# A change to a kernel

A Trainium2 kernel in raw Bass. Each change is traced through the code before it is run; then its result is given, and at the end why.

## The inputs

From the reference program:

~~~python
D_MODEL = 1024
BATCH = 1
SEQ = 256
DEPTH = 2
N_META = 16
D_RNN = D_MODEL
LRU_HEADS = 16
LRU_HEAD_DIM = D_RNN // LRU_HEADS
CONV_A = 4
LRU_C = 8.0
D_CONV = D_MODEL
CONV_B = 3
N_GROUPS = 4
EXPERTS_PER_GROUP = 8
N_EXPERTS = N_GROUPS * EXPERTS_PER_GROUP
TOP_K = 2
D_EXPERT = D_MODEL // 2
BLK = 128
N_MIXERS = 2
N_A_LAYERS = (DEPTH + 1) // 2
N_B_LAYERS = DEPTH // 2
ALPHA = (2.0 * DEPTH) ** 0.25
BETA = (8.0 * DEPTH) ** -0.25
LN_EPS = 1e-5
SSM_GROUP = 16
N_GROUPS_2 = D_MODEL // SSM_GROUP
SSM_STATE = 64
DT_MIN = 1e-3
DT_MAX = 1e-1
N_HEADS = 8
QK_NOPE = 128
QK_ROPE = 64
V_HEAD = 128
Q_LORA = 384
KV_LORA = 256
ROPE_THETA = 10000.0
Q_BLOCK = 128
SM_SCALE = (QK_NOPE + QK_ROPE) ** -0.5
NEG_INF = -1e30
D_FF = 4 * D_MODEL
N_A_LAYERS_2 = DEPTH // 2
N_B_LAYERS_2 = DEPTH - N_A_LAYERS_2
DN_ALPHA = (2 * DEPTH) ** 0.25
DN_BETA = (8 * DEPTH) ** -0.25
RMS_EPS = 1e-6
_drawn_inputs = setup_inputs
def setup_inputs(seed=0):
    out = dict(first_inputs(seed))
    for name, value in second_inputs(seed + 1).items():
        if name != "x":
            out[name + "_2"] = value
    return out
def setup_inputs(seed=0):
    import zlib
    import numpy as np
    out = dict(_drawn_inputs(seed))
    spreads = {}
    factors = {'lru_conv_b': 3.752,
     'lru_b_a': 8.0,
     'lru_b_i': 8.0,
     'moe_b_group': 8.0,
     'moe_b_expert': 7.02,
     'ssm_lam_re_2': 64.0,
     'ssm_lam_im_2': 45.768,
     'ssm_log_dt_2': 46.848,
     'ssm_b_re_2': 63.936,
     'ssm_b_im_2': 64.0,
     'ssm_c_re_2': 64.0,
     'ssm_c_im_2': 64.0,
     'kv_norm_g_2': 8.0,
     'q_norm_g_2': 8.0}
    for name, (base, spread) in spreads.items():
        noise = np.random.default_rng([zlib.crc32(name.encode()), seed]).standard_normal(out[name].shape)
        drawn = base * np.exp(spread * noise) if base else spread * noise
        out[name] = __import__('jax').numpy.asarray(drawn.astype(out[name].dtype))
    for name, factor in factors.items():
        out[name] = (out[name] * factor).astype(out[name].dtype)
    return out
~~~

## The kernel

This version passes the check below. Parts that the changes do not touch are left out, as marked.

~~~python
from contextlib import ExitStack
import math
import numpy as np
import concourse.bass as bass
from concourse import mybir
F32 = mybir.dt.float32
I32 = mybir.dt.int32
U32 = mybir.dt.uint32
ALU = mybir.AluOpType
ACT = mybir.ActivationFunctionType
AX = mybir.AxisListType
P = 128
D = 1024
DC = D // P
NMETA = 16
# ... lines 16 to 21 left out
NG, EPG = 4, 8
NE = NG * EPG
DE = D // 2
CAP = 32
ROUND_ROWS = NE * CAP
MAX_ROUNDS = -(-T // CAP)
# ... lines 28 to 34 left out
HEADS, NOPE, ROPE, VH = 8, 128, 64, 128
QL, KVL = 384, 256
SM_SCALE = (NOPE + ROPE) ** -0.5
# ... lines 38 to 45 left out
def first_and_second_block(nc, a, out):
    xs_dram = nc.dram_tensor("expert_rows_in", [MAX_ROUNDS * ROUND_ROWS, D], F32).ap()
    ys_dram = nc.dram_tensor("expert_rows_out", [MAX_ROUNDS * ROUND_ROWS, D], F32).ap()
    rot_dram = nc.dram_tensor("s5_rotations", [4, P, SLOT], F32).ap()
    ctx = ExitStack()
    with ctx:
        def sb(name, shape, dt=F32):
            return ctx.enter_context(nc.sbuf_tensor(name, shape, dt))
        ln_blocks = {"mix0": [0, 1, 2], "ffn0": [0, 1, 2], "mix1": [1, 2], "ffn1": [1, 2],
                     "s5": [1, 2], "mlp0": [1, 2], "mla": [1, 2], "mlp1": [1, 2]}
        ln_order = list(ln_blocks)
        shared, base = {}, {}
        def share(kind, counts):
            total = 0
            for name, n in counts:
                shared[name], base[name] = kind, total
                total += n
        for kind in ("var", "sd", "normed"):
            share(kind, [(f"{n}_{kind}", len(b)) for n, b in ln_blocks.items()])
        for kind in ("turned", "hT"):
            share(kind, [(f"x_{kind}", 6)] + [(f"{n}_{kind}", 2 * len(b)) for n, b in ln_blocks.items()])
        share("mixed", [(f"{n}_mixed", len(b)) for n, b in ln_blocks.items() if not n.startswith("ffn")])
        share("piece", [(f"{n}_piece", 7 if n.startswith("mlp") else 1) for n in ln_blocks if not n.startswith("ffn")])
# ... lines 69 to 80 stand in the diff
                                                 "maps_ready", "angles")])
        share("act_constants", [("lam_exp", 1), ("p_dt", 1), ("p_tanh", 1), ("p_sin", 4), ("s5_ncre", 1), ("a_tab", 3),
                                ("latent_rms", 2), ("ckvT", 1), ("cqT_a", 2), ("cqT", 1)])
        share("pe_constants", [("par_turned", 1), ("s5_coef_turned", 1), ("s5_bb_turned", 1), ("ckv_turned", 1),
                               ("cq_turned", 1), ("qr_turned", 2), ("kr_turned", 1)])
        share("evacuated", [("lru_evac", 16), ("sc_cg_out", 8), ("s5_g", 8), ("glu_sig", 8)])
        share("left_ready", [("lru_z", 8), ("sc_z", 8), ("s5_y", 8), ("glu_done", 8), ("oT", 8)])
        share("gated", [("lru_conv", 8), ("sc_gated", 8), ("s5_rotated", ST)])
        share("projected", [("lru_proj", 16), ("sc_cg", 8), ("glu_proj", 8)])
        share("projected_2", [("lru_gated", 8), ("sc_v", 8), ("s5_bu", ST), ("scores", 2 * HEADS)])
        share("projected_3", [("sc_bg", 8), ("s5_summed", ST), ("weighed", HEADS)])
        sems = {}
        def S(name):
            name = shared.get(name, name)
            if name not in sems:
                sems[name] = nc.alloc_semaphore(name)
            return sems[name]
        def nth(name, count):
            return S(name), base.get(name, 0) + count
# ... lines 100 to 103 left out
        tmp_a = sb("tmp_a", [P, D])
        rowb = sb("rowb", [P, D])
# ... lines 106 to 108 left out
        before = sb("before", [P, P])
        par = sb("par", [P, DC, 12])
        w_route = sb("w_route", [P, 2, DC, NG + NE])
        b_route = sb("b_route", [1, 2, NG + NE])
        iota_e = sb("iota_e", [P, NE])
# ... lines 114 to 119 left out
        gates = sb("gates", [P, 3, 2])
# ... lines 121 to 126 left out
        tmps = [tmp_a[:, :], multi[:, 2048:3072]]
        gain_bc, bias_bc = multi[:, 0:1024], multi[:, 1024:2048]
        xs_in = [multi[:, 256 * b:256 * b + 256] for b in range(2)]
        xT = [multi[:, 512 + 256 * b:768 + 256 * b].rearrange("p (k s) -> p k s", k=DC) for b in range(2)]
# ... lines 131 to 133 left out
        y_out = [multi[:, 1792 + 256 * b:2048 + 256 * b] for b in range(2)]
# ... lines 135 to 143 left out
        for i, (n, c0) in enumerate((("lru_x0", D), ("lru_x1", D + 512), ("lru_y0", 0), ("lru_y1", 512))):
            add(n, cols(lw, c0, 512), ("lru_proj", 4 * i + 4))
        def add_rows(prefix, w, pieces, stage, blocks):
            for j in range(pieces):
                over = (f"{stage}_mixed", blocks) if j == pieces - 1 else (f"{stage}_piece", j + 1)
# ... lines 149 to 164 left out
        def add_mlp(layer):
            for j in range(8):
                add(f"ff1_{layer}_{j}", cols(a["w_ff1_2"][layer], 512 * j, 512), (f"ff_proj{layer}", 4 * j + 4))
            add_rows(f"ff2_{layer}_", a["w_ff2_2"][layer], 8, f"mlp{layer}", 2)
        add_mlp(0)
        add("kv_a", cols(a["kv_w_a_2"], 0, KVL + ROPE), ("latent", 2))
# ... lines 171 to 181 left out
        for name, _, over in plan:
            if name.startswith("experts"):
# ... lines 184 to 193 left out
                turns = [t + NE // 2 for t in turns]
                for b in range(2):
                    for kind, s in order[b]:
                        holder[s] = (("down" if kind == "down" else "gate_up") + name[-1], NE - 1 + b)
# ... lines 198 to 203 left out
        def slot_wait(eng, name):
            eng.wait_ge(loaded[place[name]], 16 * (turn[name] + 1))
        def slot_view(name, k, n):
            return ring[:, place[name], 0:k * n].rearrange("p (k n) -> p k n", k=k)
        def region(start, *shape):
            n = 1
            for x in shape:
                n *= x
            v = work[:, start:start + n]
            if len(shape) == 2:
                return v.rearrange("p (a b) -> p a b", a=shape[0])
            if len(shape) == 3:
                return v.rearrange("p (a b c) -> p a b c", a=shape[0], b=shape[1])
            return v
# ... lines 218 to 228 left out
        sc_cv = [region(520 + 260 * b, TC) for b in range(2)]
        sc_a = region(1040, SEQ)
        sc_z = region(1300, DC, SEQ)
        early_rows = [region(1024 * i, 1024) for i in range(2)]
# ... lines 233 to 238 stand in the diff
        s5_t2 = region(10260, 1024)
        rot_k = region(10260, 4, SEQ)
        iota_t = region(11284, SEQ)
        s5_y = region(0, DC, SEQ)
# ... lines 243 to 248 left out
        s5_q1 = [t[:, 512 * b:512 * b + 512].rearrange("p (a n) -> p a n", a=2)
                 for t in (work[:, 9216:10240], rowb) for b in range(2)]
# ... lines 251 to 260 left out
        ckv = region(9472, 2, KVL + ROPE)
        cq = region(10112, 2, QL)
        ckvT = region(10880, KVL // P, SEQ)
        cqT = region(11392, QL // P, SEQ)
        cos_t = region(12160, 2, ROPE // 2)
        sin_t = region(12224, 2, ROPE // 2)
        ang = region(12288, 2, ROPE // 2)
        angk = region(12352, 2, ROPE // 2)
        qr_in = region(12416, HEADS, ROPE)
        qr_rot = region(12928, HEADS, ROPE)
        kr_rot = region(13440, 2, ROPE)
        prob = [region(13568 + 256 * b, SEQ) for b in range(2)] + [region(12416 + 256 * b, SEQ) for b in range(2)]
        probT = [region(14080 + 256 * b, 2, P) for b in range(2)]
        sq_sum = region(14592, 64)
        rope_u = region(14656, 512)
        pos_i = sb("pos_i", [P, 2], I32)
        pos_f = sb("pos_f", [P, 2])
        inv_f = region(15168, ROPE // 2)
        g_kv = region(15200, KVL)
        g_q = region(15456, QL)
        qr_rot_b = [qr_rot, qr_in]
        kr2 = region(15840, 2, 2, ROPE)
# ... lines 283 to 296 left out
        def _(sp):
            def slot_free(when):
                if when:
                    sp.wait_ge(*nth(when[0], when[1]))
            def load_experts(l, name):
                order, before_ = expert_at[name]
                w = {"gate": a["moe_w_gate"][l], "up": a["moe_w_up"][l], "down": a["moe_w_down"][l]}
                def load_pair(e, step, first):
                    for b in range(2):
                        for kind, s in order[b]:
                            src = w[kind][e + b]
                            if kind == "down":
                                src = src.rearrange("(q p) n -> p q n", p=P)
                                dst = ring[:, s, :].rearrange("p (q n) -> p q n", q=4)
                            else:
                                src = src.rearrange("(p k) n -> p (k n)", k=DC)
                                dst = ring[:, s, :]
                            if first:
                                slot_free(free_when[name][s])
                            else:
                                sp.wait_ge(*nth(("down" if kind == "down" else "gate_up") + str(l), step * 2 + (b - 1)))
                            sp.dma_start(dst, src).then_inc(loaded[s], 16)
                load_pair(0, 0, True)
                with sp.Fori(1, NE // 2) as step:
                    load_pair(step * 2, step, False)
                sp.wait_ge(*nth(f"rounds_known{l}", 1))
                rounds = sp.value_load(rounds_i[0:1, l:l + 1], min_val=1, max_val=MAX_ROUNDS)
                with sp.If(rounds > 1):
                    sp.wait_ge(*nth(f"down{l}", NE))
                    with sp.Fori(1, rounds) as r:
                        with sp.Fori(0, NE) as e:
                            n = (r - 1) * NE + e
                            sp.wait_ge(*nth(f"more_ready{l}", n + 1))
                            for kind, s in (("gate", 0), ("up", 1), ("down", 2)):
                                src = w[kind][e]
                                if kind == "down":
                                    src = src.rearrange("(q p) n -> p q n", p=P)
                                    dst = ring[:, s, :].rearrange("p (q n) -> p q n", q=4)
                                else:
                                    src = src.rearrange("(p k) n -> p (k n)", k=DC)
                                    dst = ring[:, s, :]
                                sp.dma_start(dst, src).then_inc(S(f"more_loaded{l}"), 16)
                        sp.wait_ge(*nth(f"more_used{l}", r * NE))
                        sp.sem_inc(S("more_rounds"), 1)
                sp.end_ifs()
            for b, (t0, n) in enumerate(BLOCKS):
                src = a["meta_tokens"] if b == 0 else a["x"][0, t0 - NMETA:t0 - NMETA + n, :]
                sp.dma_start(hres[0:n, b, :], src).then_inc(S(f"x_loaded{b}"), 16)
# ... lines 345 to 347 left out
            for src, n in vec:
                sp.dma_start(rowb[r:r + n, :], src).then_inc(S("vectors_loaded"), 16)
                r += n
            for i, w in enumerate((a["lru_w_a"][0], a["lru_w_i"][0])):
                for j in range(2):
                    sp.dma_start(w_gates[64 * j:64 * j + 64, i],
                                   w.rearrange("(m j) d e -> j d m e", j=2)[j]).then_inc(S("gates_loaded"), 16)
            names = [entry[0] for entry in plan]
            after_experts = {names[names.index(f"experts{l}") + 4]: l for l in range(2)}
            for name, src, _ in plan:
                if name in ("experts0", "experts1"):
# ... lines 359 to 365 stand in the diff
                    for b in range(2):
                        sp.wait_ge(*nth(f"rot_stored{b}", 16 * (int(name[-1]) + 1)))
                n = 1
                for x in src.shape[1:]:
                    n *= x
                dst = ring[:, s, 0:n]
                if len(src.shape) == 3:
                    dst = dst.rearrange("p (k n) -> p k n", k=src.shape[1])
                sp.dma_start(dst, src).then_inc(loaded[s], 16)
            for b in (1, 2):
                sp.wait_ge(*nth("mlp1_normed", b))
                t0 = BLOCKS[b][0] - NMETA
                sp.dma_start(out[0, t0:t0 + P, :], hres[:, b, :]).then_inc(S("stored"), 16)
            sp.wait_ge(*nth("stored", 32))
        @block.gpsimd
        def _(pool):
            step = [0]
            def link(ins):
                step[0] += 1
                ins.then_inc(S("pool_step"), 1)
                pool.wait_ge(*nth("pool_step", step[0]))
# ... lines 387 to 389 left out
            for l in range(2):
                pool.dma_start(w_route[:, l, :, 0:NG],
                               a["moe_w_group"][l].rearrange("(p k) n -> p k n", k=DC)).then_inc(S("route_loaded"), 16)
                pool.dma_start(w_route[:, l, :, NG:NG + NE],
                               a["moe_w_expert"][l].rearrange("(p k) n -> p k n", k=DC)).then_inc(S("route_loaded"), 16)
                pool.dma_start(b_route[0:1, l, 0:NG], a["moe_b_group"][l:l + 1, :]).then_inc(S("route_loaded"), 16)
                pool.dma_start(b_route[0:1, l, NG:NG + NE],
# ... lines 397 to 402 left out
            nc.gpsimd.iota(iota_e[:, :], pattern=[[1, NE]], base=0, channel_multiplier=0,
                           allow_small_or_imprecise_dtypes=True).then_inc(S("consts"), 1)
            nc.gpsimd.iota(marks[:, :], pattern=[[CAP, MAX_ROUNDS - 1]], base=CAP, channel_multiplier=0,
                           allow_small_or_imprecise_dtypes=True).then_inc(S("consts"), 1)
            nc.gpsimd.iota(int_p[:, 0:1], pattern=[[0, 1]], base=0, channel_multiplier=1).then_inc(S("consts"), 1)
            def broadcast_rows(n):
                g, b = ln_rows[n]
                i = ln_order.index(n)
                if i > 0:
                    prev = ln_order[i - 1]
                    pool.wait_ge(*nth(f"{prev}_normed", len(ln_blocks[prev])))
                rows_at = (gain_bc, bias_bc)
                if n.startswith("ffn"):
                    rows_at = early_rows
                else:
                    for dst, src in ((gain_bc, g), (bias_bc, b)):
                        pool.dma_start(dst[0:1, :], src).then_inc(S("rows_loaded"), 16)
                pool.wait_ge(*nth("rows_loaded", 32 * (i + 1)))
                for dst, src in zip((gain_bc, bias_bc), rows_at):
                    nc.gpsimd.partition_broadcast(dst, src[0:1, :], P).then_inc(S("rows_ready"), 1)
            def rows_of(dram, r0, n):
                return dram[bass.ds(r0, n), :]
            def load_s5():
                for i, src in enumerate((a["ssm_lam_re_2"][0], a["ssm_lam_im_2"][0])):
                    pool.dma_start(pre[0:SG, i, :], src).then_inc(S("s5_loaded"), 16)
                pool.dma_start(pre[0:SG, 2, 0:1], a["ssm_log_dt_2"][0].rearrange("(g o) -> g o", o=1)).then_inc(S("s5_loaded"), 16)
                for dst, src in ((s5_br, a["ssm_b_re_2"][0]), (s5_bi, a["ssm_b_im_2"][0])):
                    pool.dma_start(dst[0:SS, :].rearrange("p (g c) -> p g c", c=SC),
                                   src.rearrange("g p c -> p g c")).then_inc(S("s5_loaded"), 16)
                for i, src in enumerate((a["ssm_c_re_2"][0], a["ssm_c_im_2"][0])):
                    pool.dma_start(s5_c[:, i], src.rearrange("(m q) c p -> (q c) m p", q=8)).then_inc(S("s5_loaded"), 16)
                nc.gpsimd.iota(iota_t, pattern=[[1, SEQ]], base=0, channel_multiplier=0,
                               allow_small_or_imprecise_dtypes=True).then_inc(S("iota_t"), 1)
            def moe(l):
                blocks = ln_blocks[f"ffn{l}"]
                nb = len(blocks)
                def scatter(signal):
                    for i, b in enumerate(blocks):
                        n = BLOCKS[b][1]
                        for k in range(2):
                            pool.indirect_dma_start(
                                out=xs_dram, out_offset=bass.IndirectOffsetOnAxis(ap=slots_u[0:n, i, k:k + 1], axis=0),
# ... lines 445 to 448 left out
                scatter(f"scattered{l}")
                if l == 0:
                    load_s5()
                for dst, src in zip(early_rows, ln_rows[f"ffn{l}"]):
                    pool.dma_start(dst[0:1, :], src).then_inc(S("rows_loaded"), 16)
# ... lines 454 to 467 stand in the diff
                    pool.wait_ge(*nth(f"more_zero{l}", 1))
                    with pool.Fori(1, rounds) as r:
                        for c in range(ROUND_ROWS // P):
                            pool.dma_start(rows_of(xs_dram, r * ROUND_ROWS + c * P, P), rowb[:, :])\
                                .then_inc(S(f"more_zeroed{l}"), 16)
                        pool.wait_ge(*nth(f"more_zeroed{l}", r * (16 * (ROUND_ROWS // P))))
                    with pool.Fori(1, MAX_ROUNDS) as r:
                        for c in range(ROUND_ROWS // P):
                            pool.dma_start(rows_of(ys_dram, r * ROUND_ROWS + c * P, P), rowb[:, :])\
                                .then_inc(S(f"more_cleared{l}"), 16)
                        pool.wait_ge(*nth(f"more_cleared{l}", r * (16 * (ROUND_ROWS // P))))
                    scatter(f"more_scattered{l}")
                    pool.wait_ge(*nth(f"more_scattered{l}", 32 * nb))
                    with pool.Fori(1, rounds) as r:
                        with pool.Fori(0, NE) as e:
                            n = (r - 1) * NE + e
                            row0 = r * ROUND_ROWS + e * CAP
                            for q in range(1):
                                pool.dma_start(xs_in[0], rows_of(xs_dram, row0, CAP).rearrange("s (q c) -> (s q) c", q=4))\
                                    .then_inc(S(f"more_xs{l}"), 16)
# ... lines 488 to 515 stand in the diff
            for c in range(ROUND_ROWS // P):
                pool.dma_start(xs_dram[P * c:P * c + P, :], rowb[:, :]).then_inc(S("rows_zeroed"), 16)
            moe(0)
            broadcast_rows("mix1")
            for g in range(8):
# ... lines 521 to 524 left out
            broadcast_rows("s5")
# ... lines 526 to 545 left out
            broadcast_rows("mlp0")
            broadcast_rows("mla")
# ... lines 548 to 551 left out
            for dst, src, n in ((inv_f, a["inv_freq"], ROPE // 2), (g_kv, a["kv_norm_g_2"], KVL), (g_q, a["q_norm_g_2"][0], QL)):
                pool.dma_start(dst[0:1, :], src.rearrange("(o n) -> o n", o=1)).then_inc(S("attn_rows"), 16)
            pool.wait_ge(*nth("attn_rows", 48))
            for dst in (inv_f, g_kv, g_q):
                nc.gpsimd.partition_broadcast(dst, dst[0:1, :], P).then_inc(S("attn_bc"), 1)
            broadcast_rows("mlp1")
        @block.tensor
        def _(pe):
            def transposes(n, blocks, hold, src=None, width=4):
                for i, b in enumerate(blocks):
                    m = BLOCKS[b][1]
                    pe.wait_ge(*nth(hold, i + 1)) if hold else pe.wait_ge(*nth(f"x_loaded{b}", 16))
                    for h in range(2):
                        j = 2 * i + h
                        if j >= 2:
                            pe.wait_ge(*nth(f"{n}_hT", j - 1))
                        for c in range(4):
                            mm = pe.transpose(ps[:, j % 2, c * P:c * P + m], hres[0:m, b, (4 * h + c) * P:(4 * h + c + 1) * P],
                                              ident[0:m, 0:m])
                        mm.then_inc(S(f"{n}_turned"), 1)
            def project(name, c, bank, t0, n, sem_):
                w = slot_view(name, DC, 512)
                for k in range(DC):
                    mm = pe.matmul(ps[:, bank, 0:n], w[:, k, P * c:P * c + P], hT[:, k, t0:t0 + n],
                                   start=(k == 0), stop=(k == DC - 1))
                mm.then_inc(S(sem_), 1)
            def rows_out(n, blocks, pieces, left, t_off):
# ... lines 579 to 589 left out
                for p_ in range(last - 1):
                    slot_wait(pe, pieces[p_])
                    for b in blocks:
                        mm = piece(p_, b)
                    mm.then_inc(S(f"{n}_piece"), 1)
                for b in blocks:
                    slot_wait(pe, pieces[last - 1])
                    mm = piece(last - 1, b)
                    if b == blocks[-1]:
                        mm.then_inc(S(f"{n}_piece"), 1)
                    slot_wait(pe, pieces[last])
                    piece(last, b).then_inc(S(f"{n}_mixed"), 1)
            def gate_up(eng, x, b, bank, g):
                gu = ring[:, g:g + 2, :].rearrange("p u (k n) -> p k u n", k=DC)
                for k in range(DC):
                    for q in range(4):
                        mm = pe.matmul(ps[32 * q:32 * q + 32, bank, 0:256].rearrange("p (u n) -> p u n", u=2),
                                       x[:, k, :], gu[:, k, :, P * q:P * q + P], start=(k == 0), stop=(k == DC - 1))
                return mm
            def down(hT_, bank, s):
                w = ring[:, s, :].rearrange("p (k n) -> p k n", k=4)
                for k in range(4):
                    for q in range(4):
                        mm = pe.matmul(ps[32 * q:32 * q + 32, bank, 0:256], hT_[:, 32 * k:32 * k + 32],
                                       w[:, k, 256 * q:256 * q + 256], start=(k == 0), stop=(k == 3))
                return mm
            def s5_constants(k):
# ... lines 617 to 621 left out
                if k == 5:
                    pe.wait_ge(*nth("s5_bb", 1))
                    for i, src in enumerate((s5_t0, s5_t1)):
                        for h in range(2):
                            for c in range(4):
                                mm = pe.transpose(ps[:, (0, 1, 6, 7)[2 * i + h], 256 + SS * c:256 + SS * c + SS],
                                                  src[0:SS, P * (4 * h + c):P * (4 * h + c + 1)], ident[0:SS, 0:SS])
# ... lines 629 to 635 left out
            def moe(l):
                blocks = ln_blocks[f"ffn{l}"]
                transposes(f"mix{l}", blocks, f"mix{l}_normed")
                pe.wait_ge(*nth(f"mix{l}_hT", 2 * len(blocks)))
# ... lines 640 to 642 left out
                for i, b in enumerate(blocks):
# ... lines 644 to 647 left out
                    mm = pe.matmul(ps[:, 7, 36 * i:36 * i + 36], ones[0:1, :], b_route[0:1, l, :],
                                   start=False, stop=(i == len(blocks) - 1), skip_group_check=True)
                mm.then_inc(S(f"logits{l}"), 1)
                pe.wait_ge(*nth(f"choice{l}", 1))
                nb = len(blocks)
                o = rowb[:, 800:800 + 32 * nb].rearrange("p (b e) -> p b e", b=nb)
# ... lines 654 to 661 left out
                order, turns0 = expert_at[f"experts{l}"]
                def expert(n, st, b, first=False):
                    o_ = dict(order[b])
                    g, d_ = o_["gate"], o_["down"]
                    pe.wait_ge(*nth(f"xs_loaded{l}_{b}", (st + 1) * 16))
                    for h in range(2):
                        mm = pe.transpose(ps[:, b, P * h:P * h + P], xs_in[b][:, P * h:P * h + P], ident[:, :])
                    mm.then_inc(S(f"xs_turned{l}"), 1)
                    pe.wait_ge(*nth(f"xT_ready{l}", n + 1))
                    pe.wait_ge(loaded[g], (st + (turns0[g] + 1)) * 16)
                    pe.wait_ge(loaded[g + 1], (st + (turns0[g + 1] + 1)) * 16)
                    mm = gate_up(pe, xT[b], b, 2 + b, g)
                    mm.then_inc(S(f"gate_up{l}"), 1)
                    pe.wait_ge(*nth(f"hid_ready{l}", n + 1))
                    pe.transpose(ps[:, 6 + b, 0:P], hid[b], ident[:, :]).then_inc(S(f"hid_turned{l}"), 1)
                    pe.wait_ge(*nth(f"hidT_ready{l}", n + 1))
                    pe.wait_ge(loaded[d_], (st + (turns0[d_] + 1)) * 16)
                    if not first:
                        pe.wait_ge(*nth(f"y_ready{l}", n - 1))
# ... lines 681 to 689 left out
                with pe.Fori(PREP_STEPS if l == 0 else 1, NE // 2) as i:
# ... lines 691 to 693 left out
                with pe.If(rounds > 1):
                    pe.wait_ge(*nth(f"y_ready{l}", NE))
                    with pe.Fori(1, rounds) as r:
                        with pe.Fori(0, NE) as e:
                            n = (r - 1) * NE + e
                            pe.wait_ge(*nth(f"more_xs{l}", (n + 1) * 16))
                            for h in range(2):
                                mm = pe.transpose(ps[:, 0, P * h:P * h + P], xs_in[0][:, P * h:P * h + P], ident[:, :])
                            mm.then_inc(S(f"more_turned{l}"), 1)
                            pe.wait_ge(*nth(f"more_xT{l}", n + 1))
                            pe.wait_ge(*nth(f"more_loaded{l}", (n + 1) * 48))
                            gate_up(pe, xT[0], 0, 2, 0).then_inc(S(f"more_gate_up{l}"), 1)
                            pe.wait_ge(*nth(f"more_hid{l}", n + 1))
                            pe.transpose(ps[:, 6, 0:P], hid[0], ident[:, :]).then_inc(S(f"more_hid_turned{l}"), 1)
                            pe.wait_ge(*nth(f"more_hidT{l}", n + 1))
                            down(hidT[0], 4, 2).then_inc(S(f"more_used{l}"), 1)
                pe.end_ifs()
            pe.wait_ge(*nth("ident", 1))
            transposes("x", [0, 1, 2], None)
            pe.wait_ge(*nth("vectors_loaded", 16 * 7))
            for c in range(DC):
                mm = pe.transpose(ps[:, 7, 12 * c:12 * c + 12], rowb[0:12, P * c:P * c + P], ident[0:12, 0:12])
# ... lines 716 to 747 left out
            for m in range(DC):
                for i, kind in enumerate(("cg", "v", "bg")):
                    j = 3 * m + i
                    name = f"sc_{kind}{m // 4}"
# ... lines 752 to 755 left out
                    bank = 2 + 3 * (m % 2) + i
                    t0, n = (t_first, TC) if kind != "bg" else (NMETA, SEQ)
                    project(name, m % 4, bank, t0, n, f"sc_{kind}")
# ... lines 759 to 801 left out
            for m in range(DC):
                for i, kind in enumerate("vg"):
                    name = f"glu_{kind}{m // 4}"
# ... lines 805 to 815 left out
            def mlp(layer, before_):
                transposes(before_, [1, 2], f"{before_}_normed")
                pe.wait_ge(*nth(f"{before_}_hT", 4))
                for c in range(DFF // P):
                    name = f"ff1_{layer}_{c // 4}"
                    if c % 4 == 0:
                        slot_wait(pe, name)
                    if c >= 4:
                        pe.wait_ge(*nth(f"ff_relu{layer}", c - 3))
                    project(name, c % 4, 2 + c % 4, NMETA, SEQ, f"ff_proj{layer}")
                pe.wait_ge(*nth(f"ff_sq{layer}", DFF // P))
                rows_out(f"mlp{layer}", [1, 2], [f"ff2_{layer}_{j}" for j in range(8)], ff, NMETA)
# ... lines 828 to 830 left out
            for name, n, bank in (("kv_a", KVL + ROPE, 2), ("q_a", QL, 4)):
                slot_wait(pe, name)
                w = slot_view(name, DC, n)
                for b in range(2):
                    for k in range(DC):
                        mm = pe.matmul(ps[:, bank + b, 0:n], hT[:, k, NMETA + P * b:NMETA + P * b + P], w[:, k, :],
# ... lines 837 to 860 left out
            for b in range(2):
                for hh in range(2):
                    bank = (7, 0, 1, 6)[2 * b + hh]
                    for k in range(2):
                        mm = pe.matmul(ps[:, bank, :].rearrange("p (h n) -> p h n", h=4), ckvT[:, k, P * b:P * b + P],
# ... lines 866 to 879 left out
            for b in range(2):
                bank = (7, 0)[b]
                pe.wait_ge(*nth("values_out", b + 1))
                for hh in range(2):
                    w = slot_view(f"q_b{hh}", 3, 768).rearrange("p k (h n) -> p k h n", h=4)
                    for k in range(3):
                        mm = pe.matmul(ps[:, bank, 256 * hh:256 * hh + 256].rearrange("p (h n) -> p h n", h=4),
                                       cqT[:, k, P * b:P * b + P], w[:, k, :, NOPE:NOPE + ROPE],
# ... lines 888 to 940 left out
        def _(act):
            A = nc.scalar.activation
            step = [0]
            def link(ins):
                step[0] += 1
                ins.then_inc(S("act_step"), 1)
                act.wait_ge(*nth("act_step", step[0]))
# ... lines 948 to 972 left out
            def moe(l):
                blocks = ln_blocks[f"ffn{l}"]
# ... lines 975 to 982 left out
                act.wait_ge(*nth(f"scattered{l}", 32 * nb))
                act.wait_ge(*nth(f"mix{l}_normed", nb))
                def load_rows(row0, b):
                    act.dma_start(xs_in[b], xs_dram[bass.ds(row0, CAP), :].rearrange("s (q c) -> (s q) c", q=4))\
                        .then_inc(S(f"xs_loaded{l}_{b}"), 16)
                def expert(n, b):
                    act.wait_ge(*nth(f"gate_up{l}", n + 1))
# ... lines 990 to 1007 left out
                with act.If(rounds > 1):
                    with act.Fori(1, rounds) as r:
                        with act.Fori(0, NE) as e:
                            n = (r - 1) * NE + e
                            act.wait_ge(*nth(f"more_gate_up{l}", n + 1))
# ... lines 1013 to 1074 left out
            def mlp(layer, before_):
                deviations(before_)
                evac_turned(before_, [1, 2])
                for c in range(DFF // P):
                    act.wait_ge(*nth(f"ff_proj{layer}", c + 1))
                    A(ff[:, c, :], ps[:, 2 + c % 4, 0:SEQ], ACT.Relu).then_inc(S(f"ff_relu{layer}"), 1)
# ... lines 1081 to 1088 left out
            for i, (bank, n, full, dst) in enumerate(((2, KVL, KVL + ROPE, ckv), (4, QL, QL, cq))):
                for b in range(2):
                    act.wait_ge(*nth("latent", 2 * i + b + 1))
                    A(dst[:, b, :], ps[:, bank + b, 0:full], ACT.Copy).then_inc(S("latent_out"), 1)
# ... lines 1093 to 1133 left out
        def _(dve):
            V = nc.vector
            step = [0]
            def link(ins):
                step[0] += 1
                ins.then_inc(S("dve_step"), 1)
                dve.wait_ge(*nth("dve_step", step[0]))
# ... lines 1141 to 1146 left out
            def normalised(n, i, b, write):
                m = BLOCKS[b][1]
                x = tmps[i % 2][0:m, :]
                if i == 0:
                    dve.wait_ge(*nth("rows_ready", 2 * (ln_order.index(n) + 1)))
# ... lines 1152 to 1156 left out
                src, dst, bias = write(x, hres[0:m, b, :], bias_bc[0:m, :])
                V.scalar_tensor_tensor(out=dst, in0=src, scalar=mean_var[0:m, i, 3:4], in1=bias, op0=ALU.mult, op1=ALU.add)\
                    .then_inc(S(f"{n}_normed"), 1)
            def plain(x, dst, bias):
                return x, dst, bias
            def to_packed(x, dst, bias):
                return packed(x), two(dst, P), packed(bias)
            def mix_norm(n, write=plain):
                blocks = ln_blocks[n]
                for i, b in enumerate(blocks):
                    m = BLOCKS[b][1]
                    dve.wait_ge(*nth(f"{n}_mixed", i + 1))
                    link(V.scalar_tensor_tensor(out=tmps[i % 2][0:m, :], in0=hres[0:m, b, :], scalar=ALPHA,
# ... lines 1170 to 1173 left out
            def route(l):
                nb = len(ln_blocks[f"ffn{l}"])
                rt, rb = tmp_a[:, :], rowb[:, :]
# ... lines 1177 to 1185 left out
                em, ind = v3(rb, 0, NE), v3(rb, 96, NE)
                o1, o2 = v3(rb, 192, NE), v3(rb, 288, NE)
                both = v3(rb, 800, NE)
                rank, cmp8 = v3(rb, 384, NE), v3(rb, 480, MAX_ROUNDS - 1)
# ... lines 1190 to 1194 left out
                def first_index(values, top, w, scratch, dst):
                    link(V.tensor_tensor(scratch, values, wide(top, w), ALU.is_lt))
                    link(V.scalar_tensor_tensor(out=scratch, in0=scratch, scalar=BIG, in1=iot(w), op0=ALU.mult, op1=ALU.add))
                    link(V.tensor_reduce(dst, scratch, AX.X, ALU.min))
# ... lines 1199 to 1202 left out
                V.tensor_copy(em, lo[:, :, NG:NG + NE])
# ... lines 1204 to 1210 left out
                for j in range(nb):
                    V.tensor_tensor(em4[:, j], em4[:, j], pen[:, j].unsqueeze(2).to_broadcast([P, NG, EPG]), ALU.add)\
                        .then_inc(S(f"masked{l}"), 1)
                dve.wait_ge(*nth(f"masked{l}", nb))
                for v, ix, o, last in ((v1, i1, o1, False), (v2, i2, o2, True)):
                    link(V.tensor_reduce(v, em, AX.X, ALU.max))
                    first_index(em, v, NE, ind, ix)
                    link(V.tensor_tensor(o, iot(NE), wide(ix, NE), ALU.is_equal))
# ... lines 1219 to 1232 left out
                V.tensor_copy(gates[:, 0:nb, 0], p1)
                link(V.tensor_tensor(gates[:, 0:nb, 1], p1, vexp, ALU.mult))
                dve.wait_ge(*nth(f"ranks{l}", 1))
                link(V.tensor_copy(rank, ps[:, 6, 0:32 * nb].rearrange("p (b e) -> p b e", b=nb)))
                for k, (o, ix, rk) in enumerate(((o1, i1, rk1), (o2, i2, rk2))):
# ... lines 1238 to 1242 left out
                    link(V.scalar_tensor_tensor(out=rk, in0=p2, scalar=float(ROUND_ROWS - CAP), in1=rk, op0=ALU.mult, op1=ALU.add))
                    link(V.scalar_tensor_tensor(out=rk, in0=ix, scalar=float(CAP), in1=rk, op0=ALU.mult, op1=ALU.add))
# ... lines 1245 to 1323 left out
            def prep_maps(k):
                if k == 0:
                    dve.wait_ge(*nth("s5_bb_turned", 1))
                    for i in range(2):
                        for h in range(2):
                            src = ps[:, (0, 1, 6, 7)[2 * i + h], 256:512].rearrange("p (c n) -> p c n", c=4)
                            for eo in range(2):
                                V.tensor_scalar(maps[:, i, 4 * h:4 * h + 4, SS * eo:SS * eo + SS], src, even_odd[:, eo:eo + 1], None,
# ... lines 1332 to 1357 left out
            def moe(l):
                blocks = ln_blocks[f"ffn{l}"]
                mix_norm(f"mix{l}", to_packed)
                route(l)
                def expert(n, b, pre_, xb, gb, yb):
                    dve.wait_ge(*nth(f"{pre_[0]}{l}", n + 1))
                    V.tensor_copy(xT[b].rearrange("p (q h) s -> p h q s", h=2),
                                  ps[:, xb, 0:256].rearrange("p (h s q) -> p h q s", h=2, q=4)).then_inc(S(f"{pre_[1]}{l}"), 1)
                    dve.wait_ge(*nth(f"{pre_[2]}{l}", n + 1))
                    V.tensor_tensor(hid[b], silu[b], ps[:, gb, P:2 * P], ALU.mult).then_inc(S(f"{pre_[3]}{l}"), 1)
                names_ = ("xs_turned", "xT_ready", "silu", "hid_ready")
                def pair(i, first, beside=None):
                    for b in range(2):
                        n = i * 2 + b
# ... lines 1372 to 1378 stand in the diff
                pair(0, True)
                if l == 0:
                    for st in range(1, PREP_STEPS):
                        pair(st, False, s5_constants)
                with dve.Fori(PREP_STEPS if l == 0 else 1, NE // 2) as i:
                    pair(i, False)
                rounds = dve.value_load(rounds_i[0:1, l:l + 1], min_val=1, max_val=MAX_ROUNDS)
                with dve.If(rounds > 1):
                    with dve.Fori(1, rounds) as r:
                        with dve.Fori(0, NE) as e:
                            n = (r - 1) * NE + e
                            expert(n, 0, ("more_turned", "more_xT", "more_silu", "more_hid"), 0, 2, 4)
                            dve.wait_ge(*nth(f"more_used{l}", n + 1))
                            V.tensor_copy(y_out[0], ps[:, 4, 0:256]).then_inc(S(f"more_y{l}"), 1)
                dve.end_ifs()
                nb = len(blocks)
# ... lines 1395 to 1405 stand in the diff
                    if i >= 1:
                        normalised(f"ffn{l}", i - 1, blocks[i - 1], plain)
                normalised(f"ffn{l}", nb - 1, blocks[nb - 1], plain)
            V.memset(eps_t[:, 0:1], LN_EPS)
# ... lines 1410 to 1539 left out
            def mlp(layer):
                for c in range(DFF // P):
                    dve.wait_ge(*nth(f"ff_relu{layer}", c + 1))
                    V.tensor_tensor(ff[:, c, :], ff[:, c, :], ff[:, c, :], ALU.mult).then_inc(S(f"ff_sq{layer}"), 1)
                mix_norm(f"mlp{layer}")
# ... lines 1545 to 1555 left out
            def rotate(x, dst, nh, b):
                h = ROPE // 2
# ... lines 1558 to 1561 left out
                link(V.tensor_tensor(u[1], x[:, :, h:ROPE], s, ALU.mult))
                link(V.tensor_tensor(dst[:, :, 0:h], u[0], u[1], ALU.subtract))
                V.tensor_tensor(u[0], x[:, :, 0:h], s, ALU.mult)
                link(V.tensor_tensor(u[1], x[:, :, h:ROPE], c, ALU.mult))
                return V.tensor_tensor(dst[:, :, h:ROPE], u[0], u[1], ALU.add)
# ... lines 1567 to 1569 left out
            for i, (x, n, g, sem_) in enumerate(((ckv, KVL, g_kv, "kv_normed"), (cq, QL, g_q, "q_normed"))):
                for b in range(2):
                    V.scalar_tensor_tensor(out=x[:, b, 0:n], in0=x[:, b, 0:n], scalar=sq_sum[:, 8 + 2 * i + b:9 + 2 * i + b],
                                           in1=g, op0=ALU.mult, op1=ALU.mult).then_inc(S(sem_), 1)
            dve.wait_ge(*nth("a_tab", 3))
            for b in range(2):
                link(rotate(ckv[:, b:b + 1, KVL:KVL + ROPE], kr2[:, b, 0:1, :], 1, b))
# ... lines 1577 to 1581 left out
            for b in range(2):
                dve.wait_ge(*nth("q_rope", b + 1))
                src = ps[:, (7, 0)[b], :].rearrange("p (h n) -> p h n", h=HEADS)
                rotate(src, qr_rot_b[b], HEADS, b).then_inc(S("q_rotated"), 1)
# ... lines 1586 to 1619 left out
def kernel(**inputs):
# ... lines 1621 to 1626 left out
    for name, value in inputs.items():
        v = _np.ascontiguousarray(value)
        arrays[f"in_{name}"] = v
        args[name] = nc.dram_tensor(f"in_{name}", v.shape, _mybir.dt.from_np(v.dtype), kind="ExternalInput").ap()
    freq = _np.array([10000.0 ** (-i / 32) for i in range(32)], _np.float32)
    arrays["const_inv_freq"] = freq
    args["inv_freq"] = nc.dram_tensor("const_inv_freq", freq.shape, F32, kind="ExternalInput").ap()
# ... lines 1634 to 1637 left out
~~~

## The check

Each version is built for the chip and then run in the instruction-level simulator with its race detector on. The run must end, and the outputs must be finite and agree with the reference within bounds. A version can fail by a data race, a semaphore race, a deadlock, NaN or inf, wrong values, a read of memory that it has not written, or a refusal by the build. The simulator fills memory that was never written with NaN and refuses most reads of bytes that still belong to an earlier tile.

## Change 1, to the kernel above

~~~diff
--- before.py
+++ after.py
@@ -69,12 +69,14 @@
         for kind in ("gate_up", "silu", "hid_ready", "hid_turned", "hidT_ready", "down", "y_ready", "xs_turned", "xT_ready"):
             share(kind, [(f"{kind}{l}", NE) for l in range(2)])
         for b in range(2):
-            share(f"y_stored_{b}", [(f"y_stored{l}_{b}", 64 * (NE // 2)) for l in range(2)])
+            share(f"y_stored_{b}", [(f"y_stored{l}_{b}", 16 * (NE // 2)) for l in range(2)])
             share(f"xs_loaded_{b}", [(f"xs_loaded{l}_{b}", 16 * (NE // 2)) for l in range(2)])
         for kind in ("logits", "choice", "ranks", "glog", "gexp", "vdiff", "vexp", "slots_ready", "rounds_known"):
             share(kind, [(f"{kind}{l}", 1) for l in range(2)])
-        for kind, each in (("masked", 1), ("scattered", 32), ("gathered", 32), ("rowb_free", 1)):
+        for kind, each in (("masked", 1), ("scattered", 32)):
             share(kind, [(f"{kind}{l}", each * (3 - l)) for l in range(2)])
+        for i in range(3):
+            share(f"gathered_{i}", [(f"gathered{l}_{i}", 32) for l in range(2)])
         for kind in ("ff_proj", "ff_relu", "ff_sq"):
             share(kind, [(f"{kind}{l}", DFF // P) for l in range(2)])
         share("dve_constants", [(n, 1) for n in ("par_ready", "lam", "soft", "p_half", "p_theta", "s5_coef", "s5_bb",
@@ -233,6 +235,7 @@
         pre = work[:, 3348:3348 + 24 * 64].rearrange("p (a b) -> p a b", a=24)
         s5_br, s5_bi, s5_t0, s5_t1 = (region(4884 + 1024 * i, 1024) for i in range(4))
         s5_c = region(8980, 2, DC, SS)
+        expert_rows = [[region(4884 + 1024 * (2 * i + k), 1024) for k in range(2)] for i in range(3)]
         maps = region(8192 + 4096, 4, DC, P)
         rot = [region(4884 + 2048 * b, 4, 2, SEQ) for b in range(2)]
         s5_cm = [region(10004, P), region(10132, P)]
@@ -359,7 +362,9 @@
                     load_experts(int(name[-1]), name)
                     continue
                 if name in after_experts:
-                    sp.wait_ge(*nth(f"gathered{after_experts[name]}", 64))
+                    layer = after_experts[name]
+                    for i in range(len(ln_blocks[f"ffn{layer}"])):
+                        sp.wait_ge(*nth(f"gathered{layer}_{i}", 32))
                 s = place[name]
                 slot_free(free_when[name])
                 if name.startswith("s5_rot"):
@@ -454,14 +459,13 @@
                 def store(n, b, row0, sem_, ready):
                     pool.wait_ge(*nth(ready, n))
                     pool.sem_inc(S("pool_seen"), 1)
-                    for q in range(4):
-                        pool.dma_start(ys_dram[bass.ds(row0, CAP), 256 * q:256 * q + 256],
-                                       y_out[b][32 * q:32 * q + 32, :]).then_inc(S(sem_), 16)
+                    pool.dma_start(ys_dram[bass.ds(row0, CAP), :].rearrange("s (q c) -> q s c", q=4), y_out[b])\
+                        .then_inc(S(sem_), 16)
                 with pool.Fori(0, NE // 2) as i:
                     for b in range(2):
                         store(i * 2 + (b + 1), b, i * (2 * CAP) + CAP * b, f"y_stored{l}_{b}", f"y_ready{l}")
                 for b in range(2):
-                    pool.wait_ge(*nth(f"y_stored{l}_{b}", 64 * (NE // 2)))
+                    pool.wait_ge(*nth(f"y_stored{l}_{b}", 16 * (NE // 2)))
                 rounds = pool.value_load(rounds_i[0:1, l:l + 1], min_val=1, max_val=MAX_ROUNDS)
                 with pool.If(rounds > 1):
                     nc.gpsimd.memset(rowb[:, :], 0.0).then_inc(S(f"more_zero{l}"), 1)
@@ -488,28 +492,23 @@
                             pool.wait_ge(*nth(f"more_xs{l}", (n + 1) * 16))
                             nc.gpsimd.sem_inc(S(f"more_ready{l}"), 1)
                             store(n + 1, 0, row0, f"more_stored{l}", f"more_y{l}")
-                            pool.wait_ge(*nth(f"more_stored{l}", (n + 1) * 64))
+                            pool.wait_ge(*nth(f"more_stored{l}", (n + 1) * 16))
                 pool.end_ifs()
                 def gather(table):
                     for i, b in enumerate(blocks):
                         n = BLOCKS[b][1]
-                        if i >= 2:
-                            pool.wait_ge(*nth(f"ffn{l}_normed", i - 1))
-                        if i >= 1:
-                            pool.wait_ge(*nth(f"rowb_free{l}", i))
-                        for k, dst in enumerate((tmps[i % 2], rowb[:, :])):
+                        for k in range(2):
                             pool.indirect_dma_start(
-                                out=dst[0:n, :], out_offset=None, in_=table,
+                                out=expert_rows[i][k][0:n, :], out_offset=None, in_=table,
                                 in_offset=bass.IndirectOffsetOnAxis(ap=slots_u[0:n, i, k:k + 1], axis=0))\
-                                .then_inc(S(f"gathered{l}"), 16)
-                        if i == 0:
-                            broadcast_rows(f"ffn{l}")
+                                .then_inc(S(f"gathered{l}_{i}"), 16)
                 with pool.If(rounds < 2):
                     gather(ys_dram[0:ROUND_ROWS, :])
                 pool.end_ifs()
                 with pool.If(rounds > 1):
                     gather(ys_dram)
                 pool.end_ifs()
+                broadcast_rows(f"ffn{l}")
             broadcast_rows("mix0")
             pool.wait_ge(*nth("par_ready", 1))
             link(nc.gpsimd.memset(rowb[:, :], 0.0))
@@ -1372,7 +1371,7 @@
                         expert(n, b, names_, b, 2 + b, 4 + b)
                         dve.wait_ge(*nth(f"down{l}", n + 1))
                         if not first:
-                            dve.wait_ge(*nth(f"y_stored{l}_{b}", i * 64))
+                            dve.wait_ge(*nth(f"y_stored{l}_{b}", i * 16))
                         V.tensor_copy(y_out[b], ps[:, 4 + b, 0:256]).then_inc(S(f"y_ready{l}"), 1)
                         if beside:
                             beside(n)
@@ -1395,11 +1394,10 @@
                 for i, b in enumerate(blocks):
                     m = BLOCKS[b][1]
                     x = tmps[i % 2][0:m, :]
-                    dve.wait_ge(*nth(f"gathered{l}", 32 * (i + 1)))
-                    link(V.tensor_scalar(x, x, gates[0:m, i, 0:1], None, ALU.mult))
-                    V.scalar_tensor_tensor(out=x, in0=rowb[0:m, :], scalar=gates[0:m, i, 1:2], in1=x, op0=ALU.mult, op1=ALU.add)\
-                        .then_inc(S(f"rowb_free{l}"), 1)
-                    dve.wait_ge(*nth(f"rowb_free{l}", i + 1))
+                    dve.wait_ge(*nth(f"gathered{l}_{i}", 32))
+                    y1, y2 = (t[0:m, :] for t in expert_rows[i])
+                    link(V.tensor_scalar(x, y1, gates[0:m, i, 0:1], None, ALU.mult))
+                    link(V.scalar_tensor_tensor(out=x, in0=y2, scalar=gates[0:m, i, 1:2], in1=x, op0=ALU.mult, op1=ALU.add))
                     link(V.scalar_tensor_tensor(out=two(x, DC), in0=unpacked(hres[0:m, b, :]), scalar=ALPHA, in1=two(x, DC),
                                                 op0=ALU.mult, op1=ALU.add))
                     statistics(f"ffn{l}", i, b)
~~~

### Trace

1. Hunks in order.
 - Semaphores: `y_stored` counts fall from 64 to 16 per store. `gathered` splits into `gathered_0..2`, 32 per layer. `rowb_free` goes.
 - Buffers: `expert_rows[i][k]` takes six 1024-column parts of `work` from 4884.
 - sync queue: waits every `gathered{layer}_{i}` for 32.
 - gpsimd `store`: four DMAs become one, through `"s (q c) -> q s c"`. The final wait is `16 * (NE // 2)`.
 - gpsimd more rounds: wait `(n + 1) * 16`.
 - gpsimd `gather`: destination becomes `expert_rows`, its inner waits go, and `broadcast_rows(f"ffn{l}")` moves behind both Ifs.
 - vector `pair`: wait `i * 16`.
 - vector combine: reads `expert_rows`, writes `tmps[i % 2]`.

2. Store counts. NE = 32, so each b stores 16 times per layer, which gives 256. Base for layer 1 is `16 * (NE // 2)` = 256. Vector at i=1 waits 16, meaning store 0 has landed. At i=8 it waits 128, and at i=15 it waits 240. Before store i+1 of one b can be issued, `y_ready` must advance, and that needs this wait. So only one store per b is in flight, and 16 is its full count. The Trainium skill (DMA) warns about two in-flight DMAs sharing one semaphore, and that does not arise here. More rounds: one store per n, waited `(n + 1) * 16` straight after. The counts agree.

3. Does the single store place the data correctly? `down` writes `ps[32 * q:32 * q + 32, bank, 0:256]` with `w[:, k, 256 * q:256 * q + 256]`. Partition 32q+s therefore holds row s, columns 256q onward. The DRAM view in order q, s, c enumerates q=0 s=0..31, then q=1, and so on. Partition 37 is q=1, s=5, which matches the four old pieces. The SBUF side stays `[128, 256]`, with partitions in dim 0 only. The DRAM side is `[4, 32, 256]`, with the same 32768 elements. Would the builder refuse unequal shapes? No printed line settles whether equal shapes are demanded or equal counts; the Trainium skill does not say. That stays a small risk. The last dim is contiguous at 1 KiB, and the slowest dims 4 and 128 give k = 4, still a full 16 on completion.

4. Gathered counts. For i, k=0 and k=1 give 16 each, 32 in all. Only one of `rounds < 2` and `rounds > 1` runs. Layer 0 uses i=0..2 and layer 1 uses i=0,1 with base 32. Vector waits `nth(f"gathered{l}_{i}", 32)`, so both DMAs have landed. The old shared count over several blocks is gone, so no other block's increments can meet the wait. Sync waits three semaphores for layer 0 and two for layer 1. That closes by the code.

5. Does the gather overwrite something live in layer 0? Its bytes are columns 4884 to 11028. These cover `s5_br`, `s5_bi`, `s5_t0`, `s5_t1` (4884 to 8980), `s5_c` (8980 to 10004), `s5_cm` (10004 to 10260) and part of `s5_t2`. `load_s5()` fills several of these in the same `moe(0)`, after the scatter. Their use sits in `for st in range(1, PREP_STEPS): pair(st, False, s5_constants)`, before the rest of the pairs. gpsimd waits for all 32 `y_stored`, hence all `y_ready`, and vector has issued the preparation before the last pairs. TensorE and ScalarE pass their own last expert before that too. `maps` starts at 12288, `pre` ends at 4884, and `iota_t` starts at 11284, so none is hit. Whether every read of `s5_c` lies within the preparation is in left-out lines; the printed structure says so.

6. And in layer 1? The gather writes i=0,1, columns 4884 to 8980, which are exactly `rot[0]` and `rot[1]`. Rotations go from there to `rot_dram`, counted by `rot_stored{b}`. Sync waits those before loading `s5_rot`, but that wait lies behind `load_experts` and is not upstream of the gather. Where the stores are issued and whether `moe(1)` is behind their completion is left out (521 to 524 and the start of `moe`). The Trainium skill (DMA) states that two DMAs on one queue are not ordered in completion, so program order alone would not close this. A store still in flight after sixteen expert pairs is far-fetched in time, but a clock-based detector could report it. The suspicion stays open.

7. Readers after the gather. Vector reads `expert_rows[i]` before `statistics(f"ffn{l}", i, b)`. The next mixer's writes into 4884 onward come after the normalised rows, through `ffn{l}_normed` and the transposes. Layer 0's `rot` writers follow that chain on the printed path.

8. `broadcast_rows` moved. It writes `multi[:, 0:2048]`, which overlays `xs_in`, `xT` and `y_out[0]`. It follows `y_stored` at 256 for both b, and in more rounds it follows the last `more_stored`; every expert read precedes these. Its sources `early_rows` occupy 0 to 2048 of `work`, clear of 4884. `rows_ready` still rises twice per norm. It waits only for the previous norm, and vector's `normalised` waits for it, so there is no cycle: the gather no longer waits on `ffn{l}_normed` or `rowb_free`.

9. `tmps` without the old waits. In the combine vector alone now writes them. `tmps[1]` is `multi[:, 2048:3072]` and overlaps `y_out[1]` (2048 to 2304); the `gathered` wait follows the last y store, so those reads have ended. At i=2 `tmps[0]` is rewritten just after `normalised(..., 0)` read it, a write after a read on one in-order engine. The reads after writes go through `link` at every step: scale, add, residual.

10. Operands. `tensor_scalar` and `scalar_tensor_tensor` take SBUF inputs starting at partition 0 with fp32 `[m, 1]` scalars, so no quadrant differs. Block 0 gathers n rows and reads m = n rows, so no unwritten row is read. `ys_dram` rows for round 0 are all stored before the gather, and later rounds are cleared or stored first. No memory is added, since `expert_rows` is a view of `work`.

11. Weighing. Arithmetic, layout and semaphore counts all agree. The riskiest new access is the layer 1 gather over `rot`, and next the DMA with unequal view shapes. For layer 0 the closing line is `pool.wait_ge(*nth(f"y_stored{l}_{b}", 16 * (NE // 2)))`. For layer 1 the ordering against the rotation stores rests on unprinted lines. If anything fails, a data race there would be met before wrong values, and a refusal of the store before either. The forecast is a pass, with moderate confidence.

Verdict before the run: it passes the check (chance of passing: 62 in 100).

### Result

The version failed with a data race.

~~~text
RaceCondition: Single-core race (core 0)
WRITE(tmp_a) without proper synchronization with prior op READ(tmp_a) which is DVE instruction #423, but this WRITE is only synchronized with DVE instructions through #422.
Prior Instruction I-6497 : DVE TensorScalarPtr wait:S[dve_step]>=194 out=[dt.float32@hres_set:[[3072, 16], [1, 1024]]] in=[dt.float32@tmp_a_set:[[1024, 16], [1, 1024]], dt.float32@mean_var_set+3:[[12, 16], [1, 1]], dt.float32@multi_set+1024:[[3072, 16], [1, 1024]]] op0=AluOpType.mult reverse0=False op1=AluOpType.add reverse1=False apply_transpose=False is_tensor_scalar_addr=False is_scalar_tensor_tensor=True is_tensor_tensor_scan=False negate_second_output=False  update:S[normed]++1
Current Instruction I-6499 : DVE TensorScalarPtr wait:S[gathered_2]>=32 out=[dt.float32@tmp_a_set:[[1024, 128], [1, 1024]]] in=[dt.float32@work_set+8980:[[16384, 128], [1, 1024]], dt.float32@gates_set+4:[[6, 128], [1, 1]]] op0=AluOpType.mult reverse0=False op1=AluOpType.bypass reverse1=False apply_transpose=False is_tensor_scalar_addr=False is_scalar_tensor_tensor=False is_tensor_tensor_scan=False negate_second_output=False  update:S[dve_step]++1
~~~

## Trying a fix

The message names vector instruction #423, I-6497, which reads `tmp_a` over 16 partitions, adds the bias row at `multi` column 1024 and raises `normed`. That is `normalised` for block 0. I-6499 then writes `tmp_a` from `work` column 8980, `expert_rows[2][0]`, after waiting only for `gathered_2`; this is the scale at i=2, where `tmps[i % 2]` is `tmps[0]` again. The vector engine is known complete only through #422. Before the change, `gather` waited for `ffn{l}_normed` at `i - 1` before refilling the buffer. The change dropped that wait, and `gathered_2` no longer carries it. Step 9 wrongly trusted engine order. The vector queue must wait for `ffn{l}_normed` before its own write. Restoring the wait in `gather` alone would hang, since `broadcast_rows(f"ffn{l}")` now stands behind it on the gpsimd queue and `normalised` waits for its `rows_ready`. Layer 1 has only i=0,1, so no reuse.

~~~diff
--- before.py
+++ after.py
@@ -1396,4 +1396,6 @@
                     x = tmps[i % 2][0:m, :]
                     dve.wait_ge(*nth(f"gathered{l}_{i}", 32))
+                    if i >= 2:
+                        dve.wait_ge(*nth(f"ffn{l}_normed", i - 1))
                     y1, y2 = (t[0:m, :] for t in expert_rows[i])
                     link(V.tensor_scalar(x, y1, gates[0:m, i, 0:1], None, ALU.mult))
~~~

At i=2 the wait asks for one `ffn0_normed`, base 3 plus 1, which is 4 on `normed`. I-6497 raises exactly that count and stands earlier in the same queue, so the read is complete and no deadlock arises. No buffer or total changes. The remaining risk is a later fault hidden by this one: the layer 1 gather over `rot`, whose store ordering rests on left-out lines, or a later user of `rowb`. A pass is the likelier outcome. Chance of passing: 78 in 100.

The patched version passed the check.

The pass confirms that the reported pair was the fault and that no other fault shows in the check; the patched version was not run on a chip. The patch cures the race. It adds a wait to the vector queue at i=2 alone, and the gathers into `expert_rows` stay free of it. "The vector queue must wait" is too strong: the old wait in `gather`, with `broadcast_rows(f"ffn{l}")` back ahead of it, would also order the write, through `gathered_2`.

## Why change 1 failed

The deciding rule comes from the message: between two vector instructions queue order does not count as completion of a read, so a rewrite needs a wait or an explicit drain that covers the reader. Until the change, the vector wait on the gather passed on what the gpsimd queue had waited for.

Whether a chip would give wrong values here is not shown: neither version was run on one. Stale same-engine reads after a write have been measured on trn2, but the reported pair is a read followed by a write.

The trace in hindsight. Step 9 went wrong. It reached the very pair, saying that `tmps[0]` is "rewritten just after `normalised(..., 0)` read it, a write after a read on one in-order engine", and closed it on in-order issue without a wait. The code spoke against that: `link` makes the vector queue wait on its own completions, yet `normalised` ends in `.then_inc(S(f"{n}_normed"), 1)` with no wait. Step 8 mentions the gather no longer waiting on `ffn{l}_normed`, but only to exclude a cycle. It also says that `broadcast_rows` waits only for the previous norm, while the code waits on `rows_loaded` too; the printed increments of that semaphore come from the gpsimd queue's own DMAs, so no cycle follows.

Step 11 ranked the layer 1 gather over `rot` and a refused store as the likeliest failures. The build accepted the store, and the patched version passed with that gather unchanged, so the detector found no race there; the lines that issue the rotation stores stay unprinted. The sums checked again hold: 256 per `y_stored` layer, columns 4884 to 11028, 32 per `gathered`.

To carry over. When a DMA destination moves off a reused scratch buffer and its waits go too, list which later writes of the old buffer those waits also ordered, and require a wait or an explicit drain that covers the last reader's completion, even when reader and writer share the vector queue.
